# A change to a kernel

A Trainium2 kernel in raw Bass. Each change is traced through the code before it is run; then its result is given, and at the end why.

## The inputs

From the reference program:

~~~python
D_MODEL = 1024
BATCH = 1
SEQ = 256
DEPTH = 1
GRID_W = 64
CTX_LEN = 256
NORM_EPS = 1e-6
N_MOD = 6
NA_HEADS = 16
NA_HEAD_DIM = 64
NA_WIDTH = NA_HEADS * NA_HEAD_DIM
NA_KH = 8
NA_KW = 16
ROPE_BASE = 10000.0
SSD_WIDTH = 2 * D_MODEL
SSD_HEAD_DIM = 64
SSD_HEADS = SSD_WIDTH // SSD_HEAD_DIM
SSD_GROUPS = 4
SSD_STATE = 128
SSD_CONV = 5
SSD_CHUNK = 128
SSD_XBC = SSD_WIDTH + 2 * SSD_GROUPS * SSD_STATE
N_EXPERTS = 16
EXPERT_FF = 2048
EC_CAPACITY_FACTOR = 2
IN_COLS = 3 * NA_WIDTH + SSD_WIDTH + SSD_XBC + 2 * SSD_HEADS + 2 * D_MODEL
DEPTH_2 = 2
HEAD_DIM = 64
A_HEADS = 4
A_VDIM = 2 * HEAD_DIM
B_HEADS = 8
B_BRANCHES = ((128, 1), (512, 4), (2048, 16))
B_BLOCK = 128
C_HEADS = 16
C_Q_RANK = 384
C_KV_RANK = 256
C_NOPE = 64
C_ROPE = 32
C_VDIM = 64
C_SCALE = (C_NOPE + C_ROPE) ** -0.5
IDX_HEADS = 8
IDX_DIM = 64
IDX_ROPE = 32
TOPK_MAX = 256
Q_BLOCK = 128
D_FF = 4 * D_MODEL
PLE_DIM = 256
ROPE_THETA = 10000.0
EPS = 1e-6
N_EVEN = (DEPTH_2 + 1) // 2
F32 = jnp.float32
def setup_inputs(seed=0):
    out = dict(first_inputs(seed))
    for name, value in second_inputs(seed + 1).items():
        if name != "x":
            out[name + "_2"] = value
    return out
def setup_inputs(seed=0):
    import zlib
    import numpy as np
    out = dict(_drawn_inputs(seed))
    spreads = {}
    factors = {'norm_post_ffn': 3.268,
     'na_rpb': 7.136,
     'ssd_d_skip': 4.442,
     'g_cq_2': 2.743,
     'g_ckv_2': 5.435}
    for name, (base, spread) in spreads.items():
        noise = np.random.default_rng([zlib.crc32(name.encode()), seed]).standard_normal(out[name].shape)
        drawn = base * np.exp(spread * noise) if base else spread * noise
        out[name] = jnp.asarray(drawn.astype(out[name].dtype))
    for name, factor in factors.items():
        out[name] = (out[name] * factor).astype(out[name].dtype)
    return out
~~~

## The kernel

This version passes the check below. Parts that the changes do not touch are left out, as marked.

~~~python
from contextlib import ExitStack
import numpy as np
import concourse.bass as bass
from concourse import mybir
F32 = mybir.dt.float32
F32R = mybir.dt.float32r
ALU = mybir.AluOpType
ACT = mybir.ActivationFunctionType
AX = mybir.AxisListType
P = 128
L = 256
TT = L // P
D = 1024
KT = D // P
# ... lines 15 to 19 left out
FIXED = 29120
WORK = FIXED + 4032
NA_HEADS, GRID_W, NA_KH, NA_KW = 16, 64, 8, 16
SSD_W, SSD_HEADS, SSD_G, SSD_N, CONV = 2048, 32, 4, 128, 5
GB = SSD_W // SSD_G // P
GH = SSD_HEADS // SSD_G
NE, FF, CAP = 16, 2048, 32
# ... lines 27 to 34 left out
ADA_FIRST, ADA_SET = 4, 4
# ... lines 36 to 38 left out
for _name, _n in (("b_ada", 48), ("pre_mix", 8), ("post_mix", 8), ("pre_ffn", 8), ("post_ffn", 8),
# ... lines 40 to 48 left out
def constants():
# ... lines 50 to 77 left out
    turned = np.concatenate([cr[0][:32], cr[1][:32]])
    cq_even, cq_odd = np.concatenate([plain, turned]), np.concatenate([turned, plain])
    ci = np.concatenate([turned, plain[:32], 0 * plain[:32]])
# ... lines 81 to 92 left out
    masks = np.stack([np.concatenate([m[:P, :P], m[P:, :]], 1) for m in (cmask, wmask)], 1).astype(f)
    return {"cst": cst, "tab": np.ascontiguousarray(tab.astype(f)), "tokt": np.ascontiguousarray(tokt),
            "masks": np.ascontiguousarray(masks)}
# ... lines 96 to 98 left out
def layouts(v):
# ... lines 100 to 111 left out
    pc = [col(a["b_ada"][0])] + [col(a["norm_" + n][0]) for n in ("pre_mix", "post_mix", "pre_ffn", "post_ffn")]
    pc += [cw.reshape(CONV, -1, P).transpose(2, 1, 0).reshape(P, -1), col(a["ssd_conv_b"][0][order])]
    pc += [col(a["ssd_norm"][0])]
    pc += [col(a["g_mix_pre_2"].ravel()), col(a["g_mlp_pre_2"].ravel()), col(a["g_cq_2"][0]),
           col(a["g_ckv_2"][0]), col(a["g_diff_sub_2"][0])]
    out["pcol"] = np.ascontiguousarray(np.concatenate(pc, 1))
# ... lines 118 to 164 left out
def build(nc, d, out):
    es = ExitStack()
    with es:
# ... lines 168 to 176 left out
        work = sb("work", [P, WORK])
# ... lines 178 to 187 left out
        masks = sb("masks", [P, 2, 3 * P])
# ... lines 189 to 191 left out
        mod = sb("mod", [P, 48])
# ... lines 193 to 195 left out
        gain = sb("gain", [P, 2, KT])
        lam = sb("lam", [P, 8])
        sT = sb("sT", [P, KT, 32 + 2 * (ADA_SET - 1)])
        small = sb("small", [P, 64])
        epsc = sb("epsc", [P, 1])
        bank = [es.enter_context(nc.psum_tensor(f"bank{i}", [P, 512], F32)) for i in range(8)]
# ... lines 202 to 204 left out
        tab_na = work[:, FIXED - 8 * L:FIXED - 4 * L].rearrange("p (i l) -> p i l", l=L)
        def tb(name):
            return (tab_na if name.startswith("na") else tab)[:, TAB.index(name) % 4, :]
        def pc(name, i, n=1):
            return pcol[:, PCOL[name] + i:PCOL[name] + i + n]
        ident, ones = cm("ident"), cm("ones")
        numbers = cst[:, len(CST) * P:NCST]
        class Region:
            def __init__(self, at=0, end=FIXED):
                self.at, self.end = at, end
            def take(self, *dims):
                n = int(np.prod(dims))
                v = work[:, self.at:self.at + n]
# ... lines 218 to 234 left out
        sT_ready, ada_ready, ada_copied, ada_cols = (sem(n) for n in (
            "sT_ready", "ada_ready", "ada_copied", "ada_cols"))
# ... lines 237 to 239 left out
            "post_squared", "post_gained", "post_std", "x_done", "norm_std", "norm_done", "turn_ready", "hn_made"))
        raw_ready, swap_ready, swap_freed, rope_done = (sem(n) for n in (
            "raw_ready", "swap_ready", "swap_freed", "rope_done"))
        bias_in = [sem(f"bias_in{i}") for i in range(BIASES)]
        att_scores, att_biased, att_exp, att_probs, att_turned, att_copied, att_out, att_stored = (sem(n) for n in (
            "att_scores", "att_biased", "att_exp", "att_probs", "att_turned", "att_copied", "att_out", "att_stored"))
        counts = {}
        def stepper(eng, s):
            def link(ins):
                counts[id(s)] = counts.get(id(s), 0) + 1
                ins.then_inc(s, 1)
                eng.wait_ge(s, counts[id(s)])
            return link
        barriers = {}
        def leave_stage(eng, who):
            barriers[who] = barriers.get(who, 0) + 1
            eng.drain().then_inc(stage_end, 1)
        def enter_stage(eng, who):
            eng.wait_ge(stage_end, 4 * barriers[who])
# ... lines 259 to 265 stand in the diff
                        + [("gates", 16), ("na", 8), ("ssd", 8)]
                        + [("aq", 4), ("ak", 4), ("av", 2), ("bq", 4), ("bk", 4), ("bv", 2), ("up0", 32), ("ple0", 4)]
                        + [("cin", 4), ("qi", 8), ("uk", 8), ("uv", 4), ("uq", 16), ("up1", 32), ("ple1", 5)]):
            GROUP[name] = groups
            groups += n
        CHUNK, chunks, NAME_OF = {}, [], {}
        used = [0]
        SPLIT = []
        def chunk(name, src, kt, n, released=None, split=False):
            if released is None:
                used[0] += 1
                released = (chunk_used, used[0])
            CHUNK[name] = len(chunks)
            NAME_OF[len(chunks)] = name
            chunks.append((src, kt, n, released))
            if split:
                assert kt * n <= SLOT // 2
                SPLIT.append(name)
        ASIDE, ASIDE_IN = {}, 64
        def chunk_aside(name, src, kt, n, place, after, released):
            ASIDE[name] = (len(ASIDE), src, kt, n, place, after, released)
            SPLIT.append(name)
        def shape_of(name):
            return ASIDE[name][2:4] if name in ASIDE else chunks[CHUNK[name]][1:3]
        def wait_loaded(eng, name):
            if name in ASIDE:
                eng.wait_ge(aside_in, ASIDE_IN + 16 * (ASIDE[name][0] + 1))
            else:
                eng.wait_ge(slot_full[CHUNK[name] % SLOTS], slot_count(CHUNK[name]))
        def ada_chunk(i):
            chunk(f"ada{i}", d["w_ada"][0, i], KT, 512, (ada_ready, i + 1))
        for i in range(ADA_FIRST):
            ada_chunk(i)
# ... lines 299 to 306 stand in the diff
        def narrow_chunk(name, src, n, group_end):
            chunk(name, src, KT, n, (gemm_ready, group_end), True)
        for h in (0, 1):
            for i, t in enumerate("qkv"):
                if t == "v":
                    token_chunks(f"v{h}", d["w_in_v"], h, GROUP[f"v{h}"] + 4)
                else:
                    feature_chunks(f"{t}{h}", d["w_in_qk"], 4 * i + 2 * h, 2, GROUP[f"{t}{h}"])
# ... lines 315 to 320 stand in the diff
            narrow_chunk(f"c{g}", d["w_in_bc"][0, SSD_G + g], SSD_N, GROUP[f"bc{g}"] + 2)
            feature_chunks(f"z{g}", d["w_in_z"], 2 * g, 2, GROUP[f"z{g}"])
        feature_chunks("gates", d["w_in_g"], 0, 8, GROUP["gates"])
        feature_chunks("na", d["w_na"], 0, 4, GROUP["na"])
        for u in range(4):
            for k in range(2):
                chunk(f"ssd_{u}{k}", d["w_ssd"][k, u], KT, 256, (gemm_ready, GROUP["ssd"] + 2 * u + 2) if k else None, True)
        ROWS = {}
        nrows = [0]
        def rows_chunks(name, w, split=False):
            ROWS[name] = nrows[0]
            nrows[0] += 4
            for h in range(2):
                for u in range(1 + split):
                    n = D // (1 + split)
                    chunk(f"{name}{h}{u}", w[u, h], n // P, 512,
                          (rows_ready, ROWS[name] + 3 + h), split)
        rows_chunks("out", d["w_out"], True)
        FIRST_EXPERT, EXPERT_KEPT = len(chunks), 8
# ... lines 340 to 384 left out
        def slot(name):
            c = CHUNK[name]
            _, kt, n, _ = chunks[c]
# ... lines 388 to 402 left out
        def split_lower_pool(pool, name):
            lo, hi = halves_of(name, ring_parts)
            whole = halves_of(name, ring)[0]
            _, kt, n, _ = chunks[CHUNK[name]]
# ... lines 407 to 410 left out
        def split_after(split, eng, name):
            c, left = CHUNK[name], 3
            while left:
                c += 1
                left -= not NAME_OF.get(c, "").startswith("ada")
            if NAME_OF.get(c) in SPLIT:
# ... lines 417 to 431 left out
        def feat_groups(pe, name, blocks, rows, t0, t1, first, n_groups, ready=None):
            for i in range(n_groups):
                n, block = first + i, blocks + i
                w = split_chunk(pe, name if name in CHUNK else f"{name}_{block // 2}")
# ... lines 436 to 444 left out
        def token_groups(pe, name, rows, tiles, first, after_first=lambda: None):
            for u in range(2):
                w = split_chunk(pe, f"{name}_{u}")
# ... lines 448 to 511 left out
        hn = work[:, 0:KT * L].rearrange("p (k l) -> p k l", k=KT)
        xnm = work[:, KT * L:KT * L + TT * D].rearrange("p (t n) -> p t n", t=TT)
# ... lines 514 to 615 left out
        def inverse_squares(dve, end):
# ... lines 617 to 619 left out
            sums = small[:, 48:52].rearrange("p (t h) -> p t h", h=2)
            link(dve.tensor_tensor(small[:, 52:54], sums[:, :, 0], sums[:, :, 1], ALU.add))
# ... lines 622 to 624 left out
        def close_attention_act(act, l, end, ready, counts_of, junk):
# ... lines 626 to 629 left out
            post_act(act, end, ready, counts_of, junk, 1, lambda: round_tile(act, end, 0, pc("mlp_pre2", 8 * l, 8)))
# ... lines 631 to 695 left out
        c_whole = work[:, AFTER_H:AFTER_H + KT * L].rearrange("p (k l) -> p k l", k=KT)
# ... lines 697 to 714 left out
        def upper_rows(act, i, k):
            act.activation(hT_hi[:, k, i * L:(i + 1) * L], (xT, cT)[i][:, k, :], ACT.Identity,
                           bias=(mod, modc)[i][:, k:k + 1], scale=mul1[:, i, k:k + 1]).then_inc(upper_made, 1)
        def whole_rows(dve, i, k):
            dve.tensor_scalar((x_whole, c_whole)[i][:, k, :], (xT, cT)[i][:, k, :], mul1[:, i, k:k + 1],
                              (mod, modc)[i][:, k:k + 1], ALU.mult, ALU.add).then_inc(whole_made, 1)
# ... lines 721 to 725 left out
        def ada_act(act):
# ... lines 727 to 730 left out
            act.activation(sT[:, :, 2 * ADA_SET - 2:2 * ADA_SET], cc, ACT.Silu).then_inc(sT_ready, 1)
# ... lines 732 to 772 left out
        def ada_set(pe, i, b, row=0):
            wait_chunk(pe, f"ada{i}")
            w = slot(f"ada{i}")
            left = 2 * (ADA_SET - 1 - row)
# ... lines 777 to 781 left out
        def ada_turn(pe, rows, b, at, n=2 * ADA_SET):
# ... lines 783 to 788 left out
        def ada_pe(pe):
# ... lines 790 to 799 left out
            pe.wait_ge(ada_copied, 1)
            ada_turn(pe, ada_rows[:, 0, :], bank[4], 0).then_inc(ada_cols, 1)
            ada_set(pe, 3, bank[1], 0).then_inc(ada_ready, 1)
            pe.wait_ge(ada_copied, 2)
            ada_turn(pe, ada_rows[:, 1, :], bank[4], LAST_SET, 2).then_inc(ada_cols, 1)
        def ada_dve(dve):
# ... lines 806 to 810 left out
            link(dve.tensor_reduce(pick[:, :], p4[:, 0:2 * ADA_SET, :], AX.X, ALU.add))
# ... lines 812 to 816 left out
            def first_sets(i, out):
                turned = bank[4][:, 0:LAST_SET].rearrange("p (b j i) -> p i b j", b=4, i=2)[:, i, :, 0:ADA_FIRST - 1]
                n = 4 * (ADA_FIRST - 1)
                link(dve.tensor_tensor(by_block(out[:, 0:n]), turned, by_block(pc("b_ada", 0, n)), ALU.add))
                dve.scalar_tensor_tensor(mul1[:, i, 0:4], out[:, 8:12], 1.0, pc("pre_mix", 0, 4), ALU.add, ALU.mult).then_inc(mul1_ready, 1)
            def last_set(i, out):
                turned = bank[4][:, LAST_SET:LAST_SET + 8].rearrange("p (b i) -> p i b", i=2)[:, i]
                link(dve.tensor_tensor(out[:, 12:16], turned, pc("b_ada", 12, 4), ALU.add))
                dve.scalar_tensor_tensor(mul1[:, i, 4:8], out[:, 12:16], 1.0, pc("pre_mix", 4, 4), ALU.add, ALU.mult).then_inc(mul1_ready, 1)
            def rows_of_x(k0, k1):
                for k in range(k0, k1 + 1):
                    if k < k1:
# ... lines 829 to 832 left out
            dve.tensor_copy(ada_rows[:, 0, :], bank[0][:, :]).then_inc(ada_copied, 1)
            dve.wait_ge(pcol_in, 16)
            dve.wait_ge(ada_cols, 1)
            first_sets(0, mod)
# ... lines 837 to 840 left out
            dve.tensor_copy(ada_rows[:, 1, :], bank[1][:, :]).then_inc(ada_copied, 1)
            dve.wait_ge(ada_cols, 2)
            last_set(0, mod)
# ... lines 844 to 852 left out
        SUM_AT = FIXED
        set_sum = [work[:, SUM_AT + 512 * i:SUM_AT + 512 * i + 512] for i in range(7)]
        ada_more = work[:, SUM_AT:SUM_AT + 1024].rearrange("p (h n) -> p h n", h=2)
        def ada_sum(dve, i, k0=0, k1=KT):
            link = stepper(dve, dve_step)
            w, total = slot(f"ada{i}"), set_sum[i - ADA_FIRST]
            if k0 == 0:
                wait_chunk(dve, f"ada{i}")
            for k in range(k0, k1):
                s = sT[:, k, 2 * ADA_SET - 2:2 * ADA_SET - 1]
                if k == 0:
                    link(dve.tensor_scalar(total, w[:, k, :], s, None, ALU.mult))
                elif k < KT - 1:
                    link(dve.scalar_tensor_tensor(total, w[:, k, :], s, total, ALU.mult, ALU.add))
                else:
                    dve.scalar_tensor_tensor(total, w[:, k, :], s, total, ALU.mult, ALU.add).then_inc(ada_ready, 1)
        def ada_rows_pe(pe):
            pe.wait_ge(ada_ready, ADA_FIRST + 2 * ADA_SET)
            pe.wait_ge(acs_done, 1)
            pe.wait_ge(at_done, 2)
            for h in range(2):
                for s in range(ADA_SET):
                    last = pe.matmul(bank[4 + h][32 * s:32 * s + 32, :], ones[:, 0:32], set_sum[ADA_SET * h + s], start=True, stop=True,
                                     tile_position=(0, 32 * s), skip_group_check=True)
            last.then_inc(ada_copied, 1)
        def ada_rows_act(act):
            act.wait_ge(ada_copied, 3)
            for h in range(2):
                act.copy(ada_more[:, h, :], bank[4 + h][:, :]).then_inc(ada_copied, 1)
        def ada_rest_pe(pe):
            pe.wait_ge(ada_copied, 5)
            first_of_set = ident.rearrange("p (s i) -> p i s", i=32)[:, 0, :]
# ... lines 885 to 891 stand in the diff
            dve.wait_ge(ada_cols, 3)
# ... lines 893 to 905 stand in the diff
        pick = sb("pick", [P, 2 * ADA_SET])
        LAST_SET = 8 * ADA_SET
        router_sum = small[:, 0:NE]
        def grow_pool_in(pool, i, gdiag):
            for h in range(2):
                pool.tensor_tensor(gdiag[:, 4 * h:4 * h + 4, :], ident.unsqueeze(1).broadcast_to([P, 4, P]),
                                   gain[:, i, 4 * h:4 * h + 4].unsqueeze(2).broadcast_to([P, 4, P]), ALU.mult).then_inc(gdiag_ready, 1)
        def grow_pe(pe, i, gdiag):
            pe.wait_ge(gdiag_ready, 2 * i + 2)
            for h in range(2):
                pe.matmul(bank[4 + h][:, :], ones, gdiag[:, 4 * h:4 * h + 4, :], start=True, stop=True).then_inc(grow_ready, 1)
        def grow_out(copy, eng, i):
            for h in range(2):
                eng.wait_ge(grow_ready, 2 * i + h + 1)
                copy(grow[:, 512 * h:512 * h + 512], bank[4 + h][:, :]).then_inc(grow_in, 1)
        rope_n = {"act": 0, "pe": 0, "dve": 0}
        ROPE0 = FIXED - 4 * L
        raw = work[:, ROPE0:ROPE0 + 2 * L].rearrange("p (i l) -> p i l", i=2)
        rp = work[:, ROPE0 + 2 * L:FIXED].rearrange("p (i l) -> p i l", i=2)
# ... lines 925 to 980 left out
        class Attention:
            def __init__(self, units, parts, width, bias, scale, s, pr, turned, turned_banks, score_banks=SCORES):
                self.score_banks = score_banks
                self.units, self.parts, self.width, self.bias = units, parts, width, bias
                self.scale, self.s, self.pr, self.turned, self.turned_banks = scale, s, pr, turned, turned_banks
# ... lines 986 to 1018 left out
        def att_dve(dve, A, after, lam_of=None, between={}):
# ... lines 1020 to 1059 left out
        def att_act(act, A, turned_free, between={}):
            n = A.units * A.parts
            for step in range(n + TURN):
# ... lines 1063 to 1072 left out
                if 0 <= i < n and i % A.parts == A.parts - 1:
# ... lines 1074 to 1077 left out
                    act.copy(A.turned(u), A.turned_bank(u)[:, 0:k * P].rearrange("p (k q) -> p k q", q=P)).then_inc(att_copied, 1)
# ... lines 1079 to 1119 left out
        s_more = masks.rearrange("p m c -> p (m c)")[:, 0:512]
# ... lines 1121 to 1143 left out
        def first_queries(pe):
# ... lines 1145 to 1152 left out
            for k0, k1 in ((0, KT // 2), (KT // 2, KT)):
# ... lines 1154 to 1157 left out
                for k in range(k0, k1):
# ... lines 1159 to 1161 left out
                for k in range(k0, k1):
# ... lines 1163 to 1169 left out
                for k in range(k0, k1):
# ... lines 1171 to 1215 left out
        def first_half_pe(pe):
# ... lines 1217 to 1219 left out
            token_groups(pe, "v0", hT, 4, GROUP["v0"], lambda: rope_pe(pe, GROUP["k0"] + 3, "swap16"))
            pe.wait_ge(ctx_taken, 4)
            pe.wait_ge(rope_done, 8)
            pe.wait_ge(gemm_freed, GROUP["v0"] + 4)
# ... lines 1224 to 1253 left out
        def first_half_dve(dve):
# ... lines 1255 to 1275 left out
            ada_sum(dve, 4)
            ada_sum(dve, 5)
            split_lower(dve, "q1_0")
        FILL = {1: ("q1", 0, 0, 8), 2: ("q1", 1, 0, 8), 4: ("q1", 2, 0, 8), 6: ("q1", 3, 0, 8),
                7: ("k1", 0, 0, 4), 9: ("k1", 0, 4, 8), 10: ("k1", 1, 0, 4), 12: ("k1", 1, 4, 8),
                13: ("k1", 2, 0, 4), 15: ("k1", 2, 4, 8), 17: ("k1", 3, 0, 4), 19: ("k1", 3, 4, 8)}
        SWAP_AT = {3: 0, 5: 1, 7: 2, 9: 3, 11: 4, 14: 5, 17: 6}
        def second_half_pe(pe, step):
            if step in SWAP_AT:
                rope_pe(pe, GROUP["q1"] + SWAP_AT[step], "swap16")
            if step in FILL:
                name, b, k0, k1 = FILL[step]
                n = GROUP[name] + b
                t1 = L if name == "q1" else 2 * L
                w = split_chunk(pe, f"{name}_{b // 2}")
# ... lines 1291 to 1293 left out
                for k in range(k0, k1):
                    last = product3(pe, gemm_bank(n)[:, 0:t1], [x[:, k, c:c + P] for x in w], [x[:, k, 0:t1] for x in hT],
                                    k == 0, k == KT - 1)
                if k1 == KT:
                    last.then_inc(gemm_ready, 1)
        def second_rest_pe(pe):
            token_groups(pe, "v1", hT, 4, GROUP["v1"], lambda: rope_pe(pe, GROUP["k1"] + 3, "swap16"))
# ... lines 1301 to 1310 left out
            rope_keys_act(act, 1, 3)
            split_upper(act, "v1_1")
            split_upper(act, "dt")
            take_values(act, 1)
        def second_half_dve(dve, step):
            ropes = {4: 0, 6: 1, 8: 2, 10: 3, 12: 4, 16: 5, 18: 6}
            splits = {2: "q1_1", 5: "k1_0", 9: "k1_1", 17: "v1_0"}
            if step in ropes and ropes[step] < 4:
                rope_queries_dve(dve, 1, ropes[step])
            elif step in ropes:
                rope_keys_dve(dve, 1, ropes[step] - 4)
            if step in splits:
                split_lower(dve, splits[step])
            if 7 <= step < 15:
                ada_sum(dve, 6, step - 7, step - 6)
            if step == 22:
                ada_sum(dve, 7)
        def second_rest_dve(dve):
            rope_keys_dve(dve, 1, 3)
# ... lines 1330 to 1335 stand in the diff
        def ssd_ahead_pe(pe, step):
            if step == 1:
                enter_stage(pe, "pe")
            steps_of_dt = {1: (0, 4), 3: (4, 8)}
            steps_of_x = {5: (0, 0, 4), 8: (0, 4, 8), 10: (1, 0, 4), 13: (1, 4, 8)}
            if step in steps_of_dt:
                dt_product(pe, *steps_of_dt[step])
            if step in steps_of_x:
                b, k0, k1 = steps_of_x[step]
                w = split_chunk(pe, "xs0_0")
                for k in range(k0, k1):
                    last = product3(pe, gemm_bank(GROUP["xs0"] + b)[:, :], [x[:, k, b * P:(b + 1) * P] for x in w], [x[:, k, :] for x in hT],
                                    k == 0, k == KT - 1)
                if k1 == KT:
                    last.then_inc(gemm_ready, 1)
            if step == 7:
                dt_rows_turn(pe)
        def ssd_ahead_act(act, step):
            splits = {1: "xs0_0", 8: "xs0_1"}
            if step == 5:
                dt_rows_act(act)
            elif step == 10:
                dt_exp_act(act)
            elif step == 17:
                dt_log_act(act)
            if step in splits:
# ... lines 1362 to 1368 stand in the diff
                dt_exponents_dve(dve)
            elif step == 14:
                dt_quotients_dve(dve)
# ... lines 1372 to 1380 stand in the diff
                link(pool.memset(na_bias, 0.0))
            for h in range(8 * hf + first, 8 * hf + last):
                if h >= BIASES:
                    pool.wait_ge(att_biased, 4 * ((h - BIASES) // 2) + 4)
                pool.dma_start(na_bias[:, h % BIASES, :, 0:L], d["na_bias"][h]).then_inc(bias_in[h % BIASES], 16)
        def na_scores_of(hf):
            def scores(pe, u, b):
                blk, qt, side = unit(u)
                p = slice(64 * side, 64 * side + 64)
                return pe.matmul(b[:, :], q_halves[hf][p, blk, qt * P:(qt + 1) * P], kT_halves[hf][p, blk, :], start=True, stop=True)
            return scores
        r3 = Region(AFTER_O)
        yT = r3.take(16, L)
        AFTER_Y = r3.at
        dtv = r3.take(4, 64)
        acs_at = r3.take(TT, 64)
        eacs = r3.take(TT, 64)
        wctx = r3.take(TT, 64)
# ... lines 1399 to 1409 left out
        yo2 = r3.take(GB * P)
# ... lines 1411 to 1413 left out
        def decays(n):
            return Em[:, n % EMS] if n % EMS < EMS - 1 else masks[:, :, :].rearrange("p m (c l) -> p (m c) l", l=P)
# ... lines 1416 to 1418 left out
        sp = work[:, dt_at:dt_at + 6 * 256].rearrange("p (i t h) -> p i t h", i=6, t=4)
# ... lines 1420 to 1423 left out
        nega = work[:, q_at:q_at + 64]
        sums = nc.dram_tensor("sums", (2, SSD_HEADS, L), F32).ap()
# ... lines 1426 to 1466 left out
        def dt_product(pe, k0, k1):
            w = split_chunk(pe, "dt")
            for k in range(k0, k1):
                last = product3(pe, bank[5][0:2 * SSD_HEADS, 0:2 * L], [x[:, k, :] for x in w], [x[:, k, :] for x in hT], k == 0, k == KT - 1)
            if k1 == KT:
# ... lines 1472 to 1542 left out
            link(dve.memset(acs, 0.0))
        def sums_dve(dve):
            link = stepper(dve, dve_step)
            dve.wait_ge(acs_at_ready, 1)
            ps = bank[4][:, 0:128].rearrange("p (t h) -> p t h", t=TT)
            link(dve.tensor_copy(acs_at, ps))
            dve.tensor_copy(acs[:, :, 0:64], ps).then_inc(acs_done, 1)
        def sums_rest_dve(dve):
            dve.wait_ge(ctxw_done, 2)
            dve.tensor_tensor(wctx, wctx, dtv[:, 2:4, :], ALU.mult).then_inc(at_done, 1)
            dve.wait_ge(acs_at_ready, 2)
            dve.tensor_copy(AT, bank[5][:, 0:L]).then_inc(at_done, 1)
        def ssd_pool(pool):
            units = [n for n in SPLIT[SPLIT.index("xs1_0"):SPLIT.index("gates_7") + 1] if not n.startswith("z")]
            pool.memset(cin, 0.0).then_inc(pad_zero, 1)
            pool.wait_ge(at_done, 2)
            pool.dma_start(sums.rearrange("d h l -> (d h) l"), AT[0:64, :]).then_inc(sums_out, 16)
            for name in units:
                if SPLIT[SPLIT.index(name) - 1].startswith("z"):
# ... lines 1562 to 1567 stand in the diff
            pool.dma_start(tab, d["tab"][:, 4:8, :]).then_inc(tab_in, 16)
        GATES = 16
        def pair_product(pe, g, blk):
            nb = GB * g + blk
            o = bank[4 + blk % 2]
            pe.wait_ge(yoff_done, g + 1)
            if blk >= 2:
                pe.wait_ge(y_gated, nb - 1)
            for t in range(TT):
                pe.matmul(o[:, t * P:(t + 1) * P], yoff[:, t, blk * P:(blk + 1) * P], ident, start=t == 0, stop=False,
                          skip_group_check=True)
            pe.wait_ge(seg_done, 2 * nb + 2)
            for dr in range(2):
                for s, c0, c1, l0 in TILES_OF[dr]:
                    for side in range(2):
                        r = 2 * blk + side
                        last = pe.matmul(o[64 * side:64 * side + 64, l0:l0 + (c1 - c0) * P], xdt[:, dr, s, r * HD:(r + 1) * HD],
                                         decays(GH * g + r)[:, c0:c1, :], start=False, stop=True, skip_group_check=True)
            last.then_inc(y_ready, 1)
        def squares_bank(g):
            return bank[4 if g < SSD_G - 1 else 6]
        def squares_sum(pe, g, blocks):
            for blk in blocks:
                pe.wait_ge(y_sq, GB * g + blk + 1)
                pe.matmul(squares_bank(g)[:, 0:L], ones, ysq[:, blk % 2, :], start=blk == 0, stop=blk == GB - 1).then_inc(y_tot, 1)
        def ssd_pe(pe):
            def turn(g, i):
                n = 5 * g + i
                pe.wait_ge(conv_silu, XB * g + (GB + 1 if i == 4 else GB))
                if i >= 2:
                    pe.wait_ge(xt_done, n - 1)
                elif g:
                    pe.wait_ge(yoff_done, g)
                for b in range(GB if i < 4 else TT):
                    src = conv[:, b, i // 2, (i % 2) * P:(i % 2 + 1) * P] if i < 4 else conv[:, 4, 1, b * P:(b + 1) * P]
                    last = pe.transpose(bank[6 + i % 2][:, b * P:(b + 1) * P], src, ident)
                last.then_inc(xt_ready, 1)
            def scores(g):
# ... lines 1606 to 1611 stand in the diff
            def states(g):
                pe.wait_ge(xt_done, 5 * g + 5)
                for dr in range(2):
                    for t in range(TT):
                        pe.wait_ge(xw_done, 4 * g + 2 * t + dr + 1)
                        last = pe.matmul(bank[6 + dr][:, :], bst[:, t, :], xw[:, dr, t, :], start=t == 0, stop=t == TT - 1)
                    last.then_inc(h0_ready, 1)
            def carried(g):
                if g:
                    pe.wait_ge(y_std, g)
                for dr in range(2):
                    pe.wait_ge(h0_done, 2 * g + dr + 1)
                    if dr == 1:
                        pe.wait_ge(cb_done, g + 1)
                    for t in range(TT):
                        pe.matmul(bank[4 + 2 * t + dr][:, :], convC[:, t * P:(t + 1) * P], h0[:, dr, :], start=True, stop=True).then_inc(yoff_ready, 1)
            def gate_block(g, b):
                feat_groups(pe, f"z{g}", b, hT, 0, L, GROUP[f"z{g}"] + b, 1)
            def gates(i):
                feat_groups(pe, "gates", i, hT, 0, L, GROUP["gates"] + i, 1)
            for g in range(SSD_G):
                if g:
                    x_block(pe, g, 0)
                    states(g - 1)
                    x_block(pe, g, 1)
                    carried(g - 1)
                x_block(pe, g, 2)
                if g == 0:
                    dt_sums(pe)
                for i in range(3):
                    x_block(pe, g, 3 + i)
                    if g:
                        pair_product(pe, g - 1, i)
                    elif i == 0:
                        dt_turn(pe)
                gate_block(g, 0)
                gate_block(g, 1)
                if g:
                    pair_product(pe, g - 1, 3)
                else:
                    ada_rows_pe(pe)
# ... lines 1653 to 1660 stand in the diff
                turn(g, 2)
                gate_block(g, 3)
                turn(g, 3)
                if g:
                    squares_sum(pe, g - 1, (2, 3))
                turn(g, 4)
                scores(g)
            g = SSD_G - 1
            gates(0)
            states(g)
            gates(1)
            carried(g)
            n = 2
            for blk, ahead in enumerate((3, 2, 2, 1)):
                for i in range(ahead):
# ... lines 1676 to 1681 stand in the diff
            squares_sum(pe, g, (2, 3))
            for i in range(12, GATES):
                gates(i)
        def ssd_act(act):
            def bring_sums(n):
                act.dma_start(abc[:, n % 2], sums[:, n, :].partition_broadcast(P)).then_inc(abc_in[n % 2], 16)
            def lower_decay(n):
                act.wait_ge(abc_in[n % 2], 16 * (n // 2 + 1))
                if n >= EMS:
                    act.wait_ge(y_ready, (n - EMS) // 2 + 1)
                e = decays(n)
                for dr in range(2):
                    for s, c0, c1, l0 in TILES_OF[dr]:
                        last = act.activation(e[:, c0:c1, :].rearrange("p c l -> p (c l)"), abc[:, n % 2, dr, l0:l0 + (c1 - c0) * P],
                                              ACT.Relu, bias=acs_at[:, s, 32 * dr + n:32 * dr + n + 1], scale=-1.0)
                last.then_inc(seg_lowered, 1)
            def raise_decay(n):
                act.wait_ge(seg_lowered, n + 1)
# ... lines 1700 to 1763 left out
            split_after(split_upper, act, "xs0_0")
# ... lines 1765 to 1838 left out
        def ssd_dve(dve):
# ... lines 1840 to 1844 left out
            def convolve(g, b):
# ... lines 1846 to 1851 left out
                link(dve.tensor_scalar(c, x[:, :, 0:L], pc("conv_w", m * CONV), pc("conv_b", m), ALU.mult, ALU.add))
                for k in range(1, CONV):
                    ins = dve.scalar_tensor_tensor(c, x[:, :, k:k + L], pc("conv_w", m * CONV + k), c, ALU.mult, ALU.add)
# ... lines 1855 to 1861 left out
            def split_z(g, u):
                dve.wait_ge(lo_made, SPLIT.index(f"z{g}_{u}"))
                split_lower(dve, f"z{g}_{u}")
# ... lines 1865 to 1868 left out
            def normalise(g):
                dve.wait_ge(y_std, g + 1)
                link(dve.reciprocal(rstd, rstd))
                for nb in range(GB * g, GB * g + GB):
                    dve.scalar_tensor_tensor(yT[:, nb, :], yT[:, nb, :], pc("ssd_norm", nb), rstd, ALU.mult, ALU.mult).then_inc(y_norm, 1)
            def weight(g, i):
                dve.wait_ge(xt_ready, 5 * g + i + 1)
                src = per_head(bank[6 + i % 2][:, :])
                if i < 2:
                    if g and i == 0:
                        dve.wait_ge(y_ready, GB * g)
                    elif i == 0:
                        dve.wait_ge(sums_out, 16)
                    link(dve.tensor_tensor(per_head(yoff[:, i, :]), src,
                                           spread(heads[:, SKIP0 + GH * g:SKIP0 + GH * g + GH]), ALU.mult))
                for dr in range(2):
                    h = slice(32 * dr + GH * g, 32 * dr + GH * g + GH)
                    if i < 2:
                        ins = dve.tensor_tensor(per_head(xdt[:, dr, i, :]), src, spread(dtv[:, i, h]), ALU.mult)
                        if dr == 0:
                            link(ins)
                    else:
                        ins = dve.tensor_tensor(per_head(xw[:, dr, i - 2, :]), src, spread(wctx[:, i - 2, h]), ALU.mult)
                        ins.then_inc(xw_done, 1)
                if i >= 2:
                    dve.wait_ge(xw_done, 4 * g + 2 * (i - 1))
                    ins = dve.drain()
                ins.then_inc(xt_done, 1)
# ... lines 1897 to 1908 left out
            def add_carried(g):
                for dr in range(2):
                    for t in range(TT):
                        dve.wait_ge(yoff_ready, 4 * g + 2 * dr + t + 1)
                        w = spread(eacs[:, t, 32 * dr + GH * g:32 * dr + GH * g + GH])
                        link(dve.tensor_tensor(per_head(yo2), per_head(bank[4 + 2 * t + dr][:, :]), w, ALU.mult))
                        ins = dve.tensor_tensor(yoff[:, t, :], yoff[:, t, :], yo2, ALU.add)
                        if dr == 0 or t == 0:
                            link(ins)
                ins.then_inc(yoff_done, 1)
                dve.wait_ge(yoff_done, g + 1)
            dt_dve(dve)
            split_lower(dve, "b0")
            convolve(0, 0)
            convolve(0, 1)
            sums_dve(dve)
            convolve(0, 2)
            split_lower(dve, "c0")
            sums_rest_dve(dve)
            convolve(0, 3)
            split_z(0, 0)
# ... lines 1930 to 1940 stand in the diff
                convolve(g, 1)
                add_carried(g - 1)
                mask_heads(g - 1, 0, 2)
                convolve(g, 2)
                mask_heads(g - 1, 2, 4)
                convolve(g, 3)
                gate_heads(g - 1, 0)
                split_z(g, 0)
                mask_heads(g - 1, 4, 6)
                convolve(g, 4)
                gate_heads(g - 1, 1)
                split_z(g, 1)
                mask_heads(g - 1, 6, 8)
                convolve(g, 5)
                gate_heads(g - 1, 2)
                gate_heads(g - 1, 3)
                for i in range(4):
                    weight(g, i)
                mask_scores(g)
                if g > 1:
                    normalise(g - 2)
            g = SSD_G - 1
            add_carried(g)
            mask_heads(g, 0, 4)
            normalise(g - 1)
            gate_heads(g, 0)
            mask_heads(g, 4, 6)
            gate_heads(g, 1)
# ... lines 1969 to 1974 stand in the diff
            dve.wait_ge(lo_made, SPLIT.index("na_0"))
            for u in range(3):
                split_lower(dve, f"na_{u}")
        def logits_start(pe):
            pe.matmul(bank[0][:, 0:NE], ones, router_sum, start=True, stop=False)
        def logits_shift(pe):
            pe.matmul(bank[4][:, 0:NE], ones, router_sum, start=True, stop=True).then_inc(shift_ready, 1)
        def logits(pe, t):
            for k in range(KT):
                if t == 0 and k == 0:
                    pe.wait_ge(row_turned, 2)
                    logits_start(pe)
                elif t == 1 and k % 4 == 0:
                    pe.wait_ge(row_turned, 3 + k // 4)
                last = pe.matmul(bank[t][:, 0:NE], hn[:, k, t * P:(t + 1) * P], router[:, k, :],
                                 start=t == 1 and k == 0, stop=k == KT - 1)
            last.then_inc(logits_ready, 1)
        def merge_pe(pe):
# ... lines 1993 to 2083 left out
        tmp5 = work[:, r5.at:r5.at + 4 * 512].rearrange("p (j n) -> p j n", j=4)
# ... lines 2085 to 2094 left out
        affT, left = (work[:, KT * L - i * L:KT * L - (i - 1) * L] for i in (2, 1))
# ... lines 2096 to 2099 left out
        sg = work[:, KT * L - 2 * 512:KT * L].rearrange("p (i n) -> p i n", i=2)
# ... lines 2101 to 2105 left out
        first_down = work[:, FIRST_DOWN_AT:FIXED]
# ... lines 2107 to 2176 left out
        def gathered(dve, half):
            for k in range(KT):
                dve.wait_ge(gather_ready, KT * half + k + 1)
                dve.tensor_scalar(xgT[:, HALF * (1 - half):HALF * (2 - half), k, :],
                                  bank[2 + k % 2][:, 0:HALF * CAP].rearrange("p (e c) -> p e c", e=HALF),
                                  mul2[:, k:k + 1], mod[:, 24 + k:25 + k], ALU.mult, ALU.add).then_inc(gather_read, 1)
# ... lines 2183 to 2257 left out
        more = work[:, MORE_AT:MORE_AT + MORE * SLOT].rearrange("p (s n) -> p s n", s=MORE)
        spare = [work[:, at:at + SLOT] for at in SPARE_AT]
# ... lines 2260 to 2449 left out
        for i in range(3):
            places = [HID + 8 * L * i, HID + DFF // P * L + 8 * L * i]
            asides.append(([work[:, at:at + 8 * L] for at in places],
# ... lines 2453 to 2457 left out
        square_junk = work[:, rm.at:rm.at + 512]
# ... lines 2459 to 2467 left out
        pT = work[:, FIXED - 2 * L:FIXED].rearrange("p (k l) -> p k l", k=2)
# ... lines 2469 to 2686 left out
        def mask_of(m, qt):
            return masks[:, m, 0:P] if qt == 0 else masks[:, m, P:3 * P]
# ... lines 2689 to 2742 left out
        def first_tile_act(act):
            for j in range(2):
                act.wait_ge(turn_ready, 4 * EXPERTS + j + 1)
                for k in range(4):
                    last = act.activation(whole_x[:, 4 * j + k, 0:P], turn_bank(EXPERTS, 0, j)[:, k * P:(k + 1) * P], ACT.Copy,
                                          scale=pc("mix_pre2", 4 * j + k))
                last.then_inc(x_made, 1)
        def close_experts_dve(dve):
# ... lines 2751 to 2754 left out
            for j in range(2):
                dve.wait_ge(turn_ready, 4 * EXPERTS + 2 + j + 1)
                dve.tensor_tensor(whole_x[:, 4 * j:4 * j + 4, P:L], turn_bank(EXPERTS, 1, j)[:, :].rearrange("p (k q) -> p k q", k=4),
                                  pc("mix_pre2", 4 * j, 4).unsqueeze(2).broadcast_to([P, 4, P]), ALU.mult).then_inc(x_taken, 1)
# ... lines 2759 to 2774 left out
        def ab_proj_act(act):
            split_upper(act, "ak_0")
            for t in "ab":
                for m in "qk":
                    for b in range(4):
                        rope_act(act, GROUP[t + m] + b)
                        if b % 2:
                            ab_split(split_upper, act, f"{t}{m}_{b // 2}")
# ... lines 2783 to 2816 left out
        def ab_att_pe(pe):
# ... lines 2818 to 2897 left out
            for s in range(STEPS + 2):
                if s < STEPS:
                    scores(s)
                for piece, *which in ahead.get(s, ()):
# ... lines 2902 to 2960 left out
        def ab_att_dve(dve):
# ... lines 2962 to 3002 left out
            for s in range(STEPS + 1):
# ... lines 3004 to 3011 left out
                if s == 12:
                    for r in range(2):
                        dve.wait_ge(sub_ready, r + 1)
                        dve.tensor_scalar(obT[:, 2 * r:2 * r + 2, :], bank[6 + r][:, :].rearrange("p (i l) -> p i l", i=2), pc("sub", 0),
# ... lines 3016 to 3018 left out
            close_dve(dve, ATTENTION, tmp_o, pc("mlp_pre2", 0, 8), parts=True)
# ... lines 3020 to 3030 left out
        oTc = work[:, r9.at:r9.at + KT * L].rearrange("p (k l) -> p k l", k=KT)
# ... lines 3032 to 3063 left out
        def turned_latent_input(dve, t):
            turned_tile(dve, PLE, t, pc("mix_pre2", 8, 8), True, cin_lo)
# ... lines 3066 to 3203 left out
        def c_act(act):
# ... lines 3205 to 3212 left out
            def round_latent(i):
                act.wait_ge(ct_ready, i + 1)
                gain = pc("cq", i) if i < 3 else pc("ckv", i - 3)
                act.activation(latT_hi[:, i, :], latent_bank(i)[:, 0:L], ACT.Copy, scale=gain).then_inc(lat_rounded, 1)
# ... lines 3217 to 3277 left out
        def c_dve(dve):
            link = stepper(dve, dve_step)
            def turned_block(i):
                b = latent_bank(i)
                dve.wait_ge(ct_ready, i + 1)
                if i < 5:
                    gain = pc("cq", i) if i < 3 else pc("ckv", i - 3)
                    dve.wait_ge(lat_rounded, ROUNDED_ROWS + i + 1)
                    ins = dve.scalar_tensor_tensor(latT_lo[:, i, :], b[:, 0:L], gain, latT_hi[:, i, :], ALU.mult, ALU.subtract)
# ... lines 3287 to 3362 left out
            close_dve(dve, LATENT, tmp_c, pc("mlp_pre2", 8, 8), parts=True)
# ... lines 3364 to 3367 left out
        def _(sp):
            sp.dma_start(cc, d["cc"]).then_inc(aside_in, 16)
            sp.dma_start(ident, d["cst"][:, 0:P]).then_inc(aside_in, 16)
            def load(c):
                src, kt, n, _ = chunks[c]
# ... lines 3373 to 3432 left out
            for c in range(after, len(chunks)):
# ... lines 3434 to 3441 left out
                for l, name, (done, n) in ((0, "av_0", (hn_made, 4 * (EXPERTS - 1) + 4)), (1, "qi_1", (turn_ready, 4 * PLE + 4))):
                    if c == CHUNK[name]:
                        sp.wait_ge(done, n)
                        sp.dma_start(work[:, KT * L:KT * L + TT * D], d["w_ple_proj"][l, 0, 0]).then_inc(tables_in, 16)
# ... lines 3446 to 3450 left out
        def _(pe):
# ... lines 3452 to 3456 left out
            pe.wait_ge(gemm_freed, GROUP["v1"] + 2)
# ... lines 3458 to 3475 left out
        def _(act):
# ... lines 3477 to 3502 left out
        def _(dve):
# ... lines 3504 to 3524 left out
        def _(pool):
# ... lines 3526 to 3556 left out
~~~

## The check

Each version is built for the chip and then run in the instruction-level simulator with its race detector on. The run must end, and the outputs must be finite and agree with the reference within bounds. A version can fail by a data race, a semaphore race, a deadlock, NaN or inf, wrong values, a read of memory that it has not written, or a refusal by the build. The simulator fills memory that was never written with NaN and refuses most reads of bytes that still belong to an earlier tile. The race detector takes semaphore waits and drains, with what follows from them, as order. Queue order serves between TensorE's matmuls and transposes, except in the row-tile case below; on another engine it does not order a compute instruction's write after an earlier compute instruction's read, whatever the distance. It also counts as data races, when nothing orders them, two engines on one PSUM bank and 32-partition quadrant, reads included; two matmuls from different row tiles of one tiling mode into one bank and quadrant; and two Pool instructions in which different Q7 cores both read or both write the same 16 partitions, the cores being counted from each operand's start partition. A wait on an engine's compute instruction covers its earlier compute instructions. Most reads of SBUF or PSUM bytes last written under another tensor's name are refused, padding included.

## Change 1, to the kernel above

~~~diff
--- before.py
+++ after.py
@@ -259,7 +259,7 @@
         def end_stage(eng, who):
             leave_stage(eng, who)
             enter_stage(eng, who)
-        ADA_AFTER = {"v0": (4, 5), "k1": (6, 7), "v1": (8, 9), "xs0_0": (10, 11)}
+        ADA_AFTER = {"v0": (4, 5), "k1": (6, 7), "v1": (8, 9, 10), "dt": (11,)}
         GROUP, groups = {}, 0
         for name, n in ([(f"{t}{h}", 4) for h in (0, 1) for t in "qkv"] + [("dt", 1)]
                         + [(f"{t}{g}", n) for g in range(SSD_G) for t, n in (("xs", 4), ("bc", 2), ("z", 4))]
@@ -299,8 +299,6 @@
         def feature_chunks(name, w, first, n, group):
             for u in range(n):
                 chunk(f"{name}_{u}", w[0, first + u], KT, 256, (gemm_ready, group + 2 * u + 2), f"{name}_{u}" != "aq_0")
-                for i in ADA_AFTER.get(f"{name}_{u}", ()):
-                    ada_chunk(i)
         def token_chunks(name, w, h, group_end):
             for u in range(2):
                 chunk(f"{name}_{u}", w[u, h], 4, 512, (gemm_ready, group_end) if u else None, True)
@@ -315,6 +313,8 @@
                 for i in ADA_AFTER.get(f"{t}{h}", ()):
                     ada_chunk(i)
         narrow_chunk("dt", d["w_in_dt"][0, 0], 2 * SSD_HEADS, GROUP["dt"] + 1)
+        for i in ADA_AFTER["dt"]:
+            ada_chunk(i)
         for g in range(SSD_G):
             feature_chunks(f"xs{g}", d["w_in_x"], 2 * g, 2, GROUP[f"xs{g}"])
             narrow_chunk(f"b{g}", d["w_in_bc"][0, g], SSD_N, GROUP[f"bc{g}"] + 1)
@@ -885,7 +885,7 @@
             for h in range(2):
                 for i in range(4):
                     c = 4 * ADA_SET * h + ADA_SET * i
-                    last = pe.matmul(bank[4][:, c:c + ADA_SET], ada_more[:, h, i * P:(i + 1) * P], first_of_set, start=True, stop=True)
+                    last = pe.matmul(bank[7][:, c:c + ADA_SET], ada_more[:, h, i * P:(i + 1) * P], first_of_set, start=True, stop=True)
             last.then_inc(ada_cols, 1)
         def ada_rest_dve(dve):
             link = stepper(dve, dve_step)
@@ -893,13 +893,13 @@
             n0 = 4 * ADA_FIRST
             n = 4 * ADA_SET
             for h in range(2):
-                turned = bank[4][:, n * h:n * h + n].rearrange("p (b j) -> p b j", b=4)
+                turned = bank[7][:, n * h:n * h + n].rearrange("p (b j) -> p b j", b=4)
                 link(dve.tensor_tensor(by_block(mod[:, n0 + n * h:n0 + n * h + n]), turned,
                                        by_block(pc("b_ada", n0 + n * h, n)), ALU.add))
             link(dve.scalar_tensor_tensor(mul2[:, :], mod[:, 32:40], 1.0, pc("pre_ffn", 0, 8), ALU.add, ALU.mult))
             link(dve.tensor_tensor(gain[:, 0, :], mod[:, 16:24], pc("post_mix", 0, 8), ALU.mult))
-            link(dve.tensor_tensor(gain[:, 1, :], mod[:, 40:48], pc("post_ffn", 0, 8), ALU.mult))
-            moved = masks[:, 0, 0:KT * NE].rearrange("p (k e) -> p k e", k=KT)
+            dve.tensor_tensor(gain[:, 1, :], mod[:, 40:48], pc("post_ffn", 0, 8), ALU.mult).then_inc(ada_cols, 1)
+            moved = work[:, SUM_AT + 1024:SUM_AT + 1024 + KT * NE].rearrange("p (k e) -> p k e", k=KT)
             link(dve.tensor_tensor(moved, router[:, :, :], mod[:, 24:32].unsqueeze(2).broadcast_to([P, KT, NE]), ALU.mult))
             link(dve.tensor_reduce(router_sum, moved.rearrange("p k e -> p e k"), AX.X, ALU.add))
             dve.tensor_tensor(router[:, :, :], router[:, :, :], mul2[:, :].unsqueeze(2).broadcast_to([P, KT, NE]), ALU.mult)
@@ -1330,6 +1330,7 @@
             split_lower(dve, "v1_1")
             ada_sum(dve, 8)
             ada_sum(dve, 9)
+            ada_sum(dve, 10)
             split_lower(dve, "dt")
         def each_step(of_step):
             return {step: lambda eng, step=step: of_step(eng, step) for step in range(NA[0].units + TURN + 5)}
@@ -1362,7 +1363,7 @@
                 split_upper(act, splits[step])
         def ssd_ahead_dve(dve, step):
             splits = {2: "xs0_0", 12: "xs0_1"}
-            sums = {6: 0, 10: 2, 16: 4, 18: 6}
+            sums = {4: 0, 6: 2, 9: 4, 10: 6}
             if step in splits:
                 split_lower(dve, splits[step])
             if step == 8:
@@ -1372,9 +1373,7 @@
             elif step == 22:
                 dt_logs_dve(dve)
             if step in sums:
-                ada_sum(dve, 10, sums[step], sums[step] + 2)
-            if step == 24:
-                ada_sum(dve, 11)
+                ada_sum(dve, 11, sums[step], sums[step] + 2)
         def na_bias_pool(pool, hf, first, last):
             if hf == 0 and first == 0:
                 link = stepper(pool, pool_step)
@@ -1562,6 +1561,7 @@
                     pool.wait_ge(lo_made, SPLIT.index(name))
                 split_lower_pool(pool, name)
             pool.wait_ge(y_ready, GB * SSD_G)
+            pool.wait_ge(ada_cols, 4)
             grow_pool_in(pool, 0, gdiag4)
             pool.dma_start(masks[:, :, :], d["masks"]).then_inc(tab_in, 16)
             pool.wait_ge(gemm_ready, GROUP["gates"] + GATES)
@@ -1606,6 +1606,8 @@
                 pe.wait_ge(conv_silu, XB * g + XB)
                 if g:
                     pe.wait_ge(y_gated, GB * g)
+                else:
+                    pe.wait_ge(ada_copied, 5)
                 for s in range(TT):
                     last = pe.matmul(bank[5][:, s * L:(s + 1) * L], conv[:, 4, 0, s * P:(s + 1) * P], convC, start=True, stop=True)
                 last.then_inc(cb_ready, 1)
@@ -1653,8 +1655,6 @@
                 turn(g, 0)
                 turn(g, 1)
                 gate_block(g, 2)
-                if g == 0:
-                    ada_rest_pe(pe)
                 if g:
                     pe.wait_ge(y_gated, GB * g - 1)
                     squares_sum(pe, g - 1, (0, 1))
@@ -1676,6 +1676,8 @@
                     gates(n + i)
                 n += ahead
                 pair_product(pe, g, blk)
+                if blk == 0:
+                    ada_rest_pe(pe)
             gates(10)
             squares_sum(pe, g, (0, 1))
             gates(11)
@@ -1930,11 +1932,8 @@
             convolve(0, 4)
             split_z(0, 1)
             convolve(0, 5)
-            weight(0, 0)
-            weight(0, 1)
-            ada_rest_dve(dve)
-            weight(0, 2)
-            weight(0, 3)
+            for i in range(4):
+                weight(0, i)
             mask_scores(0)
             for g in range(1, SSD_G):
                 convolve(g, 0)
@@ -1969,6 +1968,7 @@
             mask_heads(g, 6, 8)
             gate_heads(g, 2)
             gate_heads(g, 3)
+            ada_rest_dve(dve)
             normalise(g)
             dve.wait_ge(o_gates_y_rounded, 1)
             dve.tensor_tensor(oT_lo[:, :, :], oT, oT_hi[:, :, :], ALU.subtract).then_inc(o_y_made, 1)
~~~

### Trace

1. Hunks in order.
 - `ADA_AFTER`: ada10 moves behind v1, and ada11 moves behind dt.
 - `feature_chunks` loses its ada loop, and a loop after `narrow_chunk("dt", ...)` replaces it.
 - `ada_rest_pe` writes bank 7 columns 0:32 instead of bank 4.
 - `ada_rest_dve` reads bank 7. The `gain[:, 1]` link becomes `then_inc(ada_cols, 1)`. `moved` goes from `masks` to `work[FIXED+1024:FIXED+1152]`.
 - `second_rest_dve` gains `ada_sum(dve, 10)`.
 - `ssd_ahead_dve` runs set 11 in steps 4, 6, 9, 10, and its step-24 call goes.
 - Pool waits `ada_cols` 4 before `grow_pool_in`.
 - `scores(0)` waits `ada_copied` 5.
 - `ada_rest_pe` moves from group 0 to after `pair_product(pe, 3, 0)`.
 - `ada_rest_dve` moves after `gate_heads(3, 3)`.

2. Chunk order. The new order is v1_0, v1_1, ada8, ada9, ada10, dt, ada11, xs0_0, xs0_1, b0, c0. DVE consumes v1_1, sums 8, 9, 10, the dt lower half, then xs0_0 at step 2, ada11 at steps 4 to 10, and xs0_1 at step 12. Only xs0_0 is taken ahead of its ring predecessor ada11. Could that block? Loading xs0_0 needs the chunk SLOTS places earlier to be free. With two slots that is dt, with three ada10, with four ada9. Of these, ada10 and ada9 do not need ada11. With one slot it would be ada11, but then the earlier interleavings (`split_after` looks three chunks on) could not work either. No cycle with three or four slots.

3. Release counts. An ada chunk is released at `ada_ready` i+1. Sums run 8, 9, 10, 11 on DVE, and each ends with one increment at k = 7, giving 9, 10, 11, 12. `ada_rows_pe` waits `ADA_FIRST + 2 * ADA_SET` = 12. For set 11, k runs 0-1 at step 4, 2-3 at step 6, 4-5 at step 9 and 6-7 at step 10. Only step 4 has k0 = 0, so `wait_chunk` comes before the first read. The eight terms are complete, and links order each accumulation.

4. `split_after` skips names starting with "ada" when counting three chunks. From xs0_0 it reaches xs0_1, b0, c0, before and after. `SPLIT` holds no ada name, so `SPLIT.index` values do not shift. The last value of `{"dt": (11,)}` is a tuple, so its loop is legal.

5. Sum buffers. Set 10 uses `set_sum[6]`, `work[FIXED+3072:FIXED+3584]`, now written before the second attention. Does an attention buffer sit there? The earlier version already wrote it from step 6 of that attention, when its buffers were in use. Set 11 indexes `set_sum[7]`, while the printed list has seven entries. The passing code also called `ada_sum(dve, 11)`, so an eighth entry must be added in a line left out. Its place is therefore unseen. Its first write moves from step 24 to step 4, when attention and dt work are active. If that buffer were borrowed from attention, this would race. The printed lines do not place it, so this stays a risk and not a finding.

6. Banks 4 and 5 in group 0. `ada_rows_pe` writes both, and ACT copies both, raising `ada_copied` to 4 and 5. The removed `ada_rest_pe` carried the PE wait for 5. What follows on PE is `turn(0, 2)`, `turn(0, 3)` and `turn(0, 4)`, on banks 6 and 7, plus `gate_block`. The next writer of bank 5 is `scores(0)`, which now has `pe.wait_ge(ada_copied, 5)`. Bank 4 is next written in `carried(0)`, later on PE. Both writes are behind ACT's reads.

7. Does bank 7 hold anything live when `ada_rest_pe` now runs? `carried(3)` writes bank 4+2+1 = 7, and `add_carried(3)` reads it. `pair_product(pe, 3, 0)` begins with `pe.wait_ge(yoff_done, 4)`, and `yoff_done` is raised after that read. `ada_rest_pe` follows on the same queue. Later pairs use `bank[4 + blk % 2]`, and the squares of group 3 use bank 6. Each matmul has full K, so there is no row-tile pair. Every turned column is written with `start=True` and nothing accumulates, so the clearing of has_written bits over the bank is harmless by the Trainium skill's page on PSUM.

8. Could PE overwrite bank 7 before DVE reads it? DVE reads after `gate_heads(3, 3)` with `dve.wait_ge(ada_cols, 3)`. After its squares PE goes on with gates through `feat_groups`, part of whose body is left out, then with the merge. `grow_pe` uses banks 4 and 5 and waits `gdiag_ready`, which stands behind Pool's `ada_cols` 4 and so behind both DVE reads. No printed write to bank 7 falls in the gap.

9. `ada_cols` values: PE raises 1, 2, 3. DVE waits for 3 before its own increment to 4, so the increments are ordered and Pool's wait for 4 has one meaning. The increment sits on `gain[:, 1]`, and `gain[:, 0]` was linked just before. Pool reads `gain[:, 0, ...]` in `grow_pool_in(pool, 0, gdiag4)`, so its data is ready.

10. Does the dropped link on `gain[:, 1]` hurt? The next instruction reads `router` and `mod[:, 24:32]`, both written earlier and linked or loaded, and writes `moved`. It touches no gain byte. `moved` and the reduction remain linked, so rewriting `router` comes after its readers. The later reader of `gain[:, 1]` comes in a later stage, far behind.

11. `moved` in `work`: 8*16 = 128 columns, at FIXED+1024 to FIXED+1152, inside WORK = FIXED+4032. Its earlier content is `set_sum[2]`, read by `ada_rows_pe` on PE, and DVE has waited `ada_cols` 3, a later PE increment. `ada_more` at FIXED to FIXED+1024 stays clear of it. The old place in `masks` would now collide with `decays`, whose last buffer is `masks`; the move avoids that.

12. `ada_more` must now survive from group 0 to group 3. The printed scan buffers come from `Region(AFTER_O)`, with default `end=FIXED`, which keeps them below it. Lines 1399-1413 are partly left out, so reuse above FIXED cannot be wholly excluded. `router_sum` in `small[:, 0:16]` had to survive the whole scan before, so a later write there meets nothing new.

13. Circular waits. DVE's `ada_cols` 3 needs PE past `pair_product(3, 0)`. That needs `yoff_done` 4 and the masked heads of block 0, which DVE gives before `gate_heads(g, 0)`. Pool's wait depends only on DVE, which at that point waits for PE, and the Pool split units are already done. `normalise(3)` needs `y_std`, from squares after `gate_heads` and before PE needs Pool. No cycle.

14. `mod[:, 16:48]`, `mul2` and the scaled `router` are produced later. The first printed uses are `gathered` and `logits`, in later stages. DVE's `o_y_made` increments and the `y_norm` increments of `normalise(3)` follow these writes in order, and a wait for them covers the earlier instructions.

15. Weighing: every traced place closes. The riskiest new access is bank 7 in `ada_rest_pe`, closed by `pe.wait_ge(yoff_done, g + 1)`. What remains is the unseen location of `set_sum[7]` and any unseen reuse above FIXED; a fault there would show as a data race or as wrong values. The forecast is a pass.

Verdict before the run: it passes the check (chance of passing: 68 in 100).

### Result

The version passed the check. It also gave the right result on a Trainium2 chip.

## Why change 1 passed

A near version failed with a data race:

~~~text
PsumBankConflict: PSUM bank conflict (core 0): PE WRITE(bank5) and the earlier Activation READ(bank5) both use PSUM bank 5, partitions 0-31, and nothing orders them: the earlier instruction is Activation instruction #169 and engine PE is only synchronized with Activation instructions through #165.
Prior Instruction I-9860 : ACT TensorCopy out=[dt.float32@work_set+29632:[[33152, 128], [1, 512]]] in=[dt.float32@bank5_set:[[512, 128], [1, 512]]]  update:S[ada_copied]++1
[cut]
~~~

From that version to this one:

~~~diff
--- before.py
+++ after.py
@@ -900,5 +900,5 @@
             link(dve.tensor_tensor(gain[:, 0, :], mod[:, 16:24], pc("post_mix", 0, 8), ALU.mult))
             dve.tensor_tensor(gain[:, 1, :], mod[:, 40:48], pc("post_ffn", 0, 8), ALU.mult).then_inc(ada_cols, 1)
-            moved = yo2[:, 0:KT * NE].rearrange("p (k e) -> p k e", k=KT)
+            moved = work[:, SUM_AT + 1024:SUM_AT + 1024 + KT * NE].rearrange("p (k e) -> p k e", k=KT)
             link(dve.tensor_tensor(moved, router[:, :, :], mod[:, 24:32].unsqueeze(2).broadcast_to([P, KT, NE]), ALU.mult))
             link(dve.tensor_reduce(router_sum, moved.rearrange("p k e -> p e k"), AX.X, ALU.add))
@@ -1607,4 +1607,6 @@
                 if g:
                     pe.wait_ge(y_gated, GB * g)
+                else:
+                    pe.wait_ge(ada_copied, 5)
                 for s in range(TT):
                     last = pe.matmul(bank[5][:, s * L:(s + 1) * L], conv[:, 4, 0, s * P:(s + 1) * P], convC, start=True, stop=True)
~~~

Moving `ada_rest_pe` out of group 0 also moves its `pe.wait_ge(ada_copied, 5)`. That wait had kept PE from reusing banks 4 and 5 before ACT finished the copies in `ada_rows_act`. The next printed PE write to bank 5 is `scores(0)`, and it now has its own `pe.wait_ge(ada_copied, 5)` in the `else` branch. The starting kernel was protected by the old wait, which came before `scores(0)` on the same queue.

The near version lacks that branch. It also keeps `moved` in `yo2`, an SBUF place, which has no part in a conflict on bank 5. Its message names a PE write against an ACT read of bank 5. The read's output is `work_set+29632`, which is FIXED 29120 + 512, so it is `ada_more[:, 1, :]`, the second copy and the one that raises `ada_copied` to 5. PE was synchronized only through ACT instruction #165, not #169. The message as cut does not name the PE instruction; it is likely a matmul of `scores(0)`. The rule, from the message and the check's text, is that two engines on one bank and 32-partition quadrant need an order, reads included. The Trainium skill's PSUM page gives the same collision as a hardware error.

The late turn is safe in bank 7: `pair_product(pe, 3, 0)` first waits for `yoff_done` 4, which follows DVE's last read in `add_carried(3)`. `ada_cols` 4 orders Pool after the new `gain[:, 0]`.

The trace in hindsight. The forecast was right. Step 6 decided it: it found the removed wait, the next bank 5 writer and the line that replaces the wait, which is the place the near version's run confirms. One reason in step 11 does not hold: `ada_rest_dve` now runs after `gate_heads(3, 3)`, which consumes the last pair product (its body is left out), so the decays in `masks` have been read by then. What the old place would meet is Pool's `pool.dma_start(masks[:, :, :], d["masks"])`, which follows the wait for `ada_cols` 4, and DVE raises that before it writes `moved`. The conclusion that `moved` had to leave `masks` stands. Step 5 rested on left-out lines for the eighth sum buffer, and step 12 on left-out scan buffers above FIXED. Step 8 relied on the unprinted part of the body of `feat_groups`, and step 2 on an unprinted SLOTS. The clean simulator run settles these doubts for the simulator's check; the right result on the chip is a separate observation.

To carry over. When a block that contains a semaphore wait is moved later on a queue, list the instructions it used to precede and check that the first one reusing the guarded PSUM bank still has that wait.
